# A change to a kernel

A Trainium2 kernel in Tile. Each change is traced through the code before it is run; then its result is given, and at the end why.

## The inputs

From the reference program:

~~~python
D_MODEL = 1024
BATCH = 1
SEQ = 1024
DEPTH = 1
CHUNK = 64
Q_BLOCK = 128
EPS = 1e-6
CONV_WIDTH = D_MODEL
CONV_KERNEL = 31
GLA_HEADS = 4
GLA_DK = D_MODEL // 2 // GLA_HEADS
GLA_DV = D_MODEL // GLA_HEADS
GLA_RANK = 16
GLA_GATE_NORM = 16.0
DIFF_HEADS = 8
DIFF_HD = D_MODEL // DIFF_HEADS // 2
DIFF_VD = 2 * DIFF_HD
FFN_HIDDEN = -(-8 * D_MODEL // (3 * 256)) * 256
IN_SPLITS = (
    CONV_WIDTH, CONV_WIDTH,
    GLA_HEADS * GLA_DK, GLA_HEADS * GLA_DK,
    GLA_HEADS * GLA_DV, GLA_HEADS * GLA_DV,
    GLA_RANK,
    DIFF_HEADS * 2 * DIFF_HD, DIFF_HEADS * 2 * DIFF_HD,
    DIFF_HEADS * DIFF_VD,
    D_MODEL, D_MODEL, D_MODEL,
)
IN_OFFSETS = tuple(sum(IN_SPLITS[:i + 1]) for i in range(len(IN_SPLITS) - 1))
IN_WIDTH = sum(IN_SPLITS)
kernel_name = 'hybrid_conv_gla_diffattn_streaming'
_first_inputs = setup_inputs
_narrow_inputs = setup_inputs
~~~

The reference program's inputs, by name, type and shape:

~~~text
x: float32 [1, 1024, 1024]
norm_mix_g: float32 [1, 1024]
w_in: float32 [1, 1024, 11280]
conv_dw: float32 [1, 31, 1024]
conv_ln_g: float32 [1, 1024]
conv_ln_b: float32 [1, 1024]
w_conv_out: float32 [1, 1024, 1024]
gla_wf_up: float32 [1, 16, 512]
gla_bf: float32 [1, 512]
gla_norm_g: float32 [1, 256]
diff_lq1: float32 [1, 64]
diff_lk1: float32 [1, 64]
diff_lq2: float32 [1, 64]
diff_lk2: float32 [1, 64]
diff_norm_g: float32 [1, 128]
w_out: float32 [1, 1024, 1024]
norm_ffn_g: float32 [1, 1024]
w_ffn_in: float32 [1, 1024, 5632]
w_ffn_out: float32 [1, 2816, 1024]
final_norm_g: float32 [1024]
~~~

## The kernel

This version passes the check below.

~~~python
import heapq
from collections import deque
import concourse.bass as bass
import concourse.tile as tile
from concourse import mybir
F32 = mybir.dt.float32
F32R = mybir.dt.float32r
U8 = mybir.dt.uint8
AF = mybir.ActivationFunctionType
ALU = mybir.AluOpType
AX = mybir.AxisListType
PSUM = bass.MemoryType.PSUM
DRAM = bass.MemoryType.DRAM
P = 128
S = 1024
D = 1024
KT = D // P
NT = S // P
HALF = 512
TAPS = 31
NH = 4
DK = 128
DV = 256
ND = 8
FT = 22
EPS = 1e-6
NEG = -3.0e38
LAMBDA_INIT = 0.2
O_VAL, O_GATE = 0, 1024
O_GQ, O_GK, O_GV, O_OG, O_F = 2048, 2560, 3072, 4096, 5120
O_DQ = 5136
O_DK, O_DV = O_DQ + 1024, O_DQ + 2048
O_MC, O_MG, O_MD = O_DQ + 3072, O_DQ + 4096, O_DQ + 5120
P_DW, P_MIX, P_LNG, P_LNB, P_BF, P_GN, P_DN = 0, 248, 256, 264, 272, 276, 278
P_END = 279
def units():
    out = []
    for h in range(NH):
        out += [("CV", 2 * h), ("A", h), ("V", h), ("CV", 2 * h + 1), ("OG", h)]
        if h < NH - 1:
            out += [("MG", h)]
    for j in range(ND // 2):
        out += [("DV", j), ("QK", 2 * j), ("MD", j), ("QK", 2 * j + 1)]
    out += [("MG", NH - 1)] + [("MC", u) for u in range(4)]
    out += [("PW", u) for u in range(4)]
    out += [("WO", u) for _ in range(2) for u in range(4)]
    for j in range(FT // 2):
        out += [("FG", j), ("FU", j)]
    out += [("FO", j) for j in range(FT // 2)]
    return out
UNITS = units()
CONV_RATE = 1.05
LAG = (3, 3, 3, 3, 4, 4, 4, 4)
SPACE = (2, 2, 2, 3, 3, 3, 4, 3)
SPACE_LAST = (1, 1, 1, 2, 2, 2, 3, 3)
def body(nc, tc, I, out):
    x_d, w_d, wf_d, wfup_d, par_d, lq_d, cst_d, msk_d, ffg_d, fng_d = I
    vec, act, pe, pool, sp = nc.vector, nc.scalar, nc.tensor, nc.gpsimd, nc.sync
    cpool = tc.alloc_tile_pool(name="cpool", bufs=1)
    big = tc.alloc_tile_pool(name="big", bufs=8)
    wp = tc.alloc_tile_pool(name="wp", bufs=2)
    dram = tc.alloc_tile_pool(name="dram", bufs=1, space=DRAM)
    ps = tc.alloc_tile_pool(name="ps", bufs=4, space=PSUM)
    yp = tc.alloc_tile_pool(name="yp", bufs=3)
    mix = tc.alloc_tile_pool(name="mix", bufs=1)
    y2 = lambda name: yp.tile([P, HALF], F32, tag="y2", name=name)
    s2 = lambda name: sp4.tile([P, HALF], F32, tag="s2", name=name, bufs=4)
    cst = cpool.tile([P, 2 * P + 8], F32, name="cst")
    par = cpool.tile([P, P_END], F32, name="par")
    msk = cpool.tile([P, P], U8, name="msk")
    sm = cpool.tile([P, 32], F32, name="sm")
    ident = cst[:, 0:P]
    one = cst[:, 2 * P:2 * P + 1].broadcast_to([P, P])
    ones = cst[:, P:2 * P]
    mhalf = cpool.tile([P, 8], F32, name="mhalf")
    vec.memset(mhalf, -0.5)
    c_d = dram.tile([KT, P, S], F32, name="c_d")
    s_d = dram.tile([P, S], F32, name="s_d")
    yg_d = dram.tile([2, P, S], F32, name="yg_d")
    gg_d = dram.tile([2, P, S], F32, name="gg_d")
    x2_d = dram.tile([NT, P, D], F32, name="x2_d")
    m_d = dram.tile([FT, P, S], F32, name="m_d")
    y_d = dram.tile([KT, P, S], F32, name="y_d")
    g_d = dram.tile([KT, P, S], F32, name="g_d")
    def bank():
        return ps.tile([P, HALF], F32, tag="pb", name="pb", bufs=4)
    def bank2():
        return ps.tile([P, 2 * HALF], F32, tag="sc", name="sc", bufs=2)
    def f(ap):
        return ap.bitcast(F32)
    def hilo(hi, lo, src):
        act.copy(hi, src)
        vec.tensor_tensor(out=lo, in0=src, in1=f(hi), op=ALU.subtract)
    def mm3(o, ah, al, bh, bl, start, stop, more=False):
        pe.matmul(o, ah, bh, start=start, stop=False, skip_group_check=more)
        pe.matmul(o, ah, bl, start=False, stop=False, skip_group_check=more)
        pe.matmul(o, al, bh, start=False, stop=stop, skip_group_check=more)
    def rstd(dst, ss, n, width):
        vec.tensor_scalar(out=dst, in0=ss, scalar1=1.0 / n, scalar2=EPS, op0=ALU.mult, op1=ALU.add)
        pool.tensor_tensor(out=dst, in0=dst, in1=mhalf[:, 0:width], op=ALU.pow)
    ready = deque()
    state = {"n": 0, "gen": None}
    def raw_half(i, hf):
        raw = wp.tile([P, 1024], F32, tag="wr", name="wr", bufs=2)
        sp.dma_start(raw, w_d[i, hf])
        return raw
    def operand(src):
        wh = wp.tile([P, HALF], F32R, tag="wh", name="wh", bufs=8)
        wl = wp.tile([P, HALF], F32R, tag="wl", name="wl", bufs=8)
        hilo(wh, wl, src)
        return wh, wl
    def pieces(i):
        w = []
        ready.append(w)
        for hf in range(2):
            raw = raw_half(i, hf)
            for q in range(2):
                w.append(operand(raw[:, q * HALF:(q + 1) * HALF]))
                yield
    def wfinish():
        if state["gen"] is not None:
            for _ in state["gen"]:
                pass
            state["gen"] = None
    def wstart():
        if state["n"] < len(UNITS) and UNITS[state["n"]][0] not in ("FG", "FU"):
            state["gen"] = pieces(state["n"])
            state["n"] += 1
    def wpiece():
        if state["gen"] is not None and next(state["gen"], 0) == 0:
            state["gen"] = None
    def unit():
        wfinish()
        if not ready:
            wstart()
            wfinish()
        w = ready.popleft()
        wstart()
        return w
    def wk(w, k, c=slice(0, 256)):
        return tuple(p[:, k % 2 * 256 + c.start:k % 2 * 256 + c.stop] for p in w[k // 2])
    events, clock = [], {"now": 0, "seq": 0, "conv": 0.0}
    convq = deque()
    def spawn(gen, after=0):
        clock["seq"] += 1
        heapq.heappush(events, (clock["now"] + after, clock["seq"], gen))
    def resume():
        due, _, gen = heapq.heappop(events)
        n = next(gen, None)
        if n is not None:
            clock["seq"] += 1
            heapq.heappush(events, (max(due, clock["now"]) + n, clock["seq"], gen))
    def taps(n):
        clock["conv"] = min(clock["conv"] + n, 2.0)
        while clock["conv"] >= 1.0 and convq:
            clock["conv"] -= 1.0
            if next(convq[0], None) is None:
                convq.popleft()
    def tick():
        if clock["now"] % 2 == 0:
            wpiece()
        clock["now"] += 1
        taps(CONV_RATE)
        while events and events[0][0] <= clock["now"]:
            resume()
    def run(gen):
        for _ in gen:
            tick()
    def drain():
        while events:
            clock["now"] = max(clock["now"], events[0][0])
            resume()
    def transposed(src, hh, hl, half, gcol):
        for k in range(KT):
            pt = bank()
            for t in range(4):
                pe.transpose(pt[:, t * P:(t + 1) * P], src[t][:, k * P:(k + 1) * P], ident)
            g = par[:, gcol + k:gcol + k + 1]
            act.activation(hh[half][k // 4][:, k % 4, :], pt, AF.Copy, scale=g)
            vec.scalar_tensor_tensor(out=hl[half][k // 4][:, k % 4, :], in0=pt, scalar=g, in1=f(hh[half][k // 4][:, k % 4, :]),
                                     op0=ALU.mult, op1=ALU.subtract)
            yield k
    def bigset(pool_, tag, name):
        t = {(i, p): [pool_.tile([P, 4, HALF], F32R, tag=tag, name=f"{name}{p}{i}{j}") for j in range(2)]
             for i in range(2) for p in range(2)}
        return [[t[i, p] for i in range(2)] for p in range(2)]
    def hk(hset, half, k, c=slice(0, HALF)):
        return hset[0][half][k // 4][:, k % 4, c], hset[1][half][k // 4][:, k % 4, c]
    def proj_t(w, c, half, hset):
        o = bank()
        for k in range(KT):
            mm3(o, *wk(w, k, slice(c * P, (c + 1) * P)), *hk(hset, half, k), k == 0, k == KT - 1)
            if k in (2, 5):
                yield
        return o
    def proj_n(w, t, hset):
        o = bank()
        for i in range(2):
            half, tt = t // 4, slice((t + i) % 4 * P, ((t + i) % 4 + 1) * P)
            for k in range(KT):
                mm3(o[:, i * 256:(i + 1) * 256], *hk(hset, half, k, tt), *wk(w, k), k == 0, k == KT - 1)
                if i * KT + k in (5, 10):
                    yield
        return o.rearrange("p (a b) -> p a b", a=2)
    def hs(half):
        return slice(half * HALF, (half + 1) * HALF)
    mskf = mix.tile([P, P], F32, tag="o4", name="mskf", bufs=2)
    sp.dma_start(mskf, msk_d)
    vec.tensor_copy(msk, mskf)
    q4 = lambda name="q4": mix.tile([P, S + 32], F32, tag="q4", name=name, bufs=10)
    hset = bigset(big, "big", "h")
    xs = [q4("xt")[:, 0:D] for _ in range(NT)]
    for t in range(4):
        sp.dma_start(xs[t], x_d[t])
    sp.dma_start(cst, cst_d)
    sp.dma_start(par, par_d)
    wf = mix.tile([P, KT, 16], F32, tag="h2", name="wf", bufs=10)
    sp.dma_start(wf, wf_d)
    wu3 = mix.tile([80, 512], F32, tag="h2", name="wu3", bufs=10)
    vec.memset(wu3, 0.0)
    wf3 = mix.tile([P, KT, 80], F32, tag="o4", name="wf3", bufs=2)
    vec.memset(wf3, 0.0)
    for j in range(3):
        pool.tensor_copy(wf3[:, :, 32 * j:32 * j + 16], wf)
        sp.dma_start(wu3[32 * j:32 * j + 16, :], wfup_d)
    wstart()
    wpiece()
    for t in range(4, NT):
        sp.dma_start(xs[t], x_d[t])
    def x_scale(t):
        junk = mix.tile([P, S], F32, tag="e4", name="junk", bufs=2)
        ss, r = sm[:, t:t + 1], sm[:, 8 + t:9 + t]
        act.activation(junk, xs[t], AF.Square, accum_out=ss)
        rstd(r, ss, D, 1)
        vec.tensor_scalar(out=xs[t], in0=xs[t], scalar1=r, scalar2=None, op0=ALU.mult)
    for t in range(4):
        x_scale(t)
    wfh = mix.tile([P, KT, 80], F32R, tag="g4", name="wfh", bufs=2)
    wfl = mix.tile([P, KT, 80], F32R, tag="g4", name="wfl", bufs=2)
    wf3h, wf3l = wfh, wfl
    hilo(wf3h, wf3l, wf3)
    for _ in transposed(xs[0:4], *hset, 0, P_MIX):
        pass
    wfinish()
    def x_rest():
        for t in range(4, NT):
            x_scale(t)
        yield 1
        for _ in transposed(xs[4:8], *hset, 1, P_MIX):
            if _ % 2:
                yield 1
    ws = q4("ws").bitcast(F32R)
    wu, sst = ws[0:80, 0:HALF], ws[:, HALF:2 * HALF]
    fl4 = q4("fl").bitcast(F32R)
    fl = [fl4[0:80, hs(i)] for i in range(2)]
    act.copy(wu, wu3)
    vec.tensor_tensor(out=wu[64:80], in0=wu3[64:80], in1=f(wu[64:80]), op=ALU.subtract)
    def low_rank(half):
        o = bank()[0:80, :]
        for k in range(KT):
            mm3(o, wf3h[:, k, :], wf3l[:, k, :], *hk(hset, half, k), k == 0, k == KT - 1)
        act.copy(fl[half], o)
        vec.tensor_tensor(out=fl[half][32:48], in0=o[32:48], in1=f(fl[half][32:48]), op=ALU.subtract)
        yield 0
    run(low_rank(0))
    spawn(x_rest(), 0)
    spawn(low_rank(1), 6)
    lq = mix.tile([P, 256], F32, tag="h2", name="lq", bufs=10)
    sp.dma_start(lq, lq_d)
    lam = cpool.tile([P, 8], F32, name="lam")
    lt = mix.tile([P, 128], F32, tag="jk", name="lt", bufs=1)
    for j in range(2):
        vec.tensor_tensor(out=lt[:, j * 64:(j + 1) * 64], in0=lq[:, j * 128:j * 128 + 64],
                          in1=lq[:, j * 128 + 64:j * 128 + 128], op=ALU.mult)
    vec.tensor_reduce(out=lam[:, 0:2], in_=lt.rearrange("p (a b) -> p a b", a=2), axis=AX.X, op=ALU.add)
    act.activation(lam[:, 2:4], lam[:, 0:2], AF.Exp)
    vec.tensor_tensor(out=lam[:, 4:5], in0=lam[:, 3:4], in1=lam[:, 2:3], op=ALU.subtract)
    vec.tensor_scalar(out=lam[:, 4:5], in0=lam[:, 4:5], scalar1=-LAMBDA_INIT, scalar2=None, op0=ALU.add)
    nlam = lam[:, 4:5]
    vec.tensor_scalar(out=lam[:, 5:6], in0=par[:, P_DN:P_DN + 1], scalar1=1.0 - LAMBDA_INIT, scalar2=None, op0=ALU.mult)
    dng = lam[:, 5:6]
    csum = q4("csum")[:, 0:S]
    def conv_taps(ct, up, acc):
        for j in range(TAPS):
            w = par[:, P_DW + ct * TAPS + j:P_DW + ct * TAPS + j + 1]
            if j == 0:
                vec.tensor_scalar(out=acc, in0=up[:, j:j + S], scalar1=w, scalar2=None, op0=ALU.mult)
            else:
                vec.scalar_tensor_tensor(out=acc, in0=up[:, j:j + S], scalar=w, in1=acc, op0=ALU.mult, op1=ALU.add)
            yield 1
        sp.dma_start(c_d[ct], acc)
        if ct == 0:
            vec.tensor_copy(csum, acc)
        else:
            vec.tensor_tensor(out=csum, in0=csum, in1=acc, op=ALU.add)
        if ct == KT - 1:
            sp.dma_start(s_d, csum)
    def conv_unit(ct):
        w = unit()
        up, acc = q4("up"), q4("acc")
        vec.memset(up[:, 0:TAPS - 1], 0.0)
        for half in range(2):
            o = yield from proj_t(w, 1, half, hset)
            sg = y2("sg")
            act.activation(sg, o, AF.Sigmoid)
            yield
            o = yield from proj_t(w, 0, half, hset)
            vec.tensor_tensor(out=up[:, TAPS - 1 + half * HALF:TAPS - 1 + (half + 1) * HALF], in0=o, in1=sg, op=ALU.mult)
            yield
        convq.append(conv_taps(ct, up, acc[:, 0:S]))
    e4 = lambda name: mix.tile([P, S], F32, tag="e4", name=name, bufs=2)
    h2 = lambda name, dt=F32R: mix.tile([P, HALF], dt, tag="h2", name=name, bufs=10)
    G = {}
    def decay(h):
        yield from ()
        t1, t2 = e4("t1"), e4("t2")
        b = par[:, P_BF + h:P_BF + h + 1]
        for half in range(2):
            o = bank()
            pe.matmul(o, wu[:, h * DK:(h + 1) * DK], fl[half], start=True, stop=True)
            act.activation(t1[:, hs(half)], o, AF.Abs, bias=b)
            vec.tensor_scalar(out=t2[:, hs(half)], in0=o, scalar1=b, scalar2=0.0, op0=ALU.add, op1=ALU.min)
        act.activation(t1, t1, AF.Exp, scale=-1.0)
        act.activation(t1, t1, AF.Ln, bias=1.0)
        vec.tensor_tensor(out=t2, in0=t2, in1=t1, op=ALU.subtract)
        v3 = lambda a: a.rearrange("p (n c) -> p n c", n=NT)
        for n in range(NT):
            vec.tensor_tensor_scan(out=v3(t1)[:, n, :], data0=one, data1=v3(t2)[:, n, :], initial=0.0,
                                   op0=ALU.mult, op1=ALU.add)
        dec = mix.tile([P, 16], F32, tag="dec", name="dec", bufs=2)
        act.activation(dec[:, 0:8], v3(t1)[:, :, 63], AF.Exp, scale=1.0 / 16)
        vec.tensor_tensor(out=v3(t2), in0=v3(t1), in1=v3(t1)[:, :, 63:64].broadcast_to([P, NT, P]), op=ALU.subtract)
        act.activation(dec[:, 8:16], v3(t2)[:, :, 127], AF.Exp, scale=1.0 / 16)
        act.activation(t1, t2, AF.Exp, scale=1.0 / 16)
        act.activation(t2, t2, AF.Exp, scale=-1.0 / 16)
        G[h] = {"ep": t1, "em": t2, "dec": dec}
    def gla_qk(h):
        w = unit()
        g = G[h]
        qh, ql, kh, kl = (q4(n).bitcast(F32R) for n in ("qh", "ql", "kh", "kl"))
        g["q"], g["k"], g["kn"] = (qh, ql), (kh, kl), []
        for half in range(2):
            o = yield from proj_t(w, 0, half, hset)
            raw = h2("qraw", F32)
            vec.scalar_tensor_tensor(out=raw, in0=o, scalar=DK ** -0.5, in1=g["ep"][:, hs(half)], op0=ALU.mult, op1=ALU.mult)
            hilo(qh[:, hs(half)], ql[:, hs(half)], raw)
            yield
        for half in range(2):
            o = yield from proj_t(w, 1, half, hset)
            raw = h2("kraw", F32)
            vec.tensor_tensor(out=raw, in0=o, in1=g["em"][:, hs(half)], op=ALU.mult)
            hilo(kh[:, hs(half)], kl[:, hs(half)], raw)
            spawn(gla_kn(g, raw), 3)
            yield
        spawn(gla_att(h), 4)
    def gla_kn(g, raw):
        pt = bank()
        for t in range(4):
            pe.transpose(pt[:, t * P:(t + 1) * P], raw[:, t * P:(t + 1) * P], ident)
        nh, nl = h2("knh"), h2("knl")
        hilo(nh, nl, pt)
        g["kn"].append((nh, nl))
        yield from ()
    def gla_v(h):
        w = unit()
        vh = mix.tile([P, NT, DV], F32R, tag="v8", name="vh", bufs=3)
        vl = mix.tile([P, NT, DV], F32R, tag="v8", name="vl", bufs=3)
        G[h]["v"] = (vh, vl)
        for t in range(0, NT, 2):
            o = yield from proj_n(w, t, hset)
            hilo(vh[:, t:t + 2, :], vl[:, t:t + 2, :], o)
            yield
        spawn(gla_core(h), 2)
    g4 = lambda name: mix.tile([P, S], F32, tag="g4", name=name, bufs=2)
    def gla_og(h):
        w = unit()
        G[h]["gate"] = [g4("gate"), g4("gate")]
        for c in range(2):
            for half in range(2):
                o = yield from proj_t(w, c, half, hset)
                act.activation(G[h]["gate"][c][:, hs(half)], o, AF.Silu)
                yield
        if h == NH - 1:
            spawn(gla_out(h), 16)
    def gla_mg(h):
        w = unit()
        if h == NH - 1:
            for c in range(2):
                for half in range(2):
                    o = yield from proj_t(w, c, half, hset)
                    sg = y2("sgg")
                    act.activation(sg, o, AF.Sigmoid)
                    sp.dma_start(gg_d[c, :, hs(half)], sg)
                    yield
            return
        if h + 1 < NH:
            spawn(decay(h + 1), 2)
        for c in range(2):
            for half in range(2):
                o = yield from proj_t(w, c, half, hset)
                sg = h2("sgm", F32)
                act.activation(sg, o, AF.Sigmoid)
                gt = G[h]["gate"][c][:, hs(half)]
                vec.tensor_tensor(out=gt, in0=gt, in1=sg, op=ALU.mult)
                G[h].setdefault("out", {})
                yield
        spawn(gla_out(h), 2)
    zs = q4("zs")
    z2, sf = zs[:, 0:HALF], [zs[:, HALF + i * DV:HALF + (i + 1) * DV] for i in range(2)]
    vec.memset(z2, 0.0)
    def gla_att(h):
        (qh, ql), (kh, kl) = G[h]["q"], G[h]["k"]
        G[h]["att"] = []
        for grp in range(2):
            at = bank()
            for p in range(4):
                t = slice((grp * 4 + p) * P, (grp * 4 + p + 1) * P)
                mm3(at[:, p * P:(p + 1) * P], kh[:, t], kl[:, t], qh[:, t], ql[:, t], True, True)
            a3 = lambda a: a.rearrange("p (n c) -> p n c", n=4)
            vec.copy_predicated(a3(z2), msk.unsqueeze(1).broadcast_to([P, 4, P]), a3(at))
            ah, al = h2("ah"), h2("al")
            hilo(ah, al, z2)
            G[h]["att"].append((ah, al))
            yield 2
    def gla_core(h):
        g = G[h]
        (qh, ql), (kh, kl), (vh, vl), dec = g["q"], g["k"], g["v"], g["dec"]
        on = []
        g["on"] = on
        sh, sl = sst[:, 0:DV], sst[:, DV:2 * DV]
        ss = mix.tile([P, 8], F32, tag="ss", name="ss", bufs=2)
        rs = mix.tile([P, 8], F32, tag="rs", name="rs", bufs=2)
        for grp in range(2):
            ah, al = g["att"][grp]
            oo = bank2().rearrange("p (n v) -> p n v", n=4)
            nh, nl = g["kn"][grp]
            o4 = mix.tile([P, 4, DV], F32, tag="o4", name="o4", bufs=2)
            for p in range(4):
                pp = grp * 4 + p
                t = slice(pp * P, (pp + 1) * P)
                c = slice(p * P, (p + 1) * P)
                mm3(oo[:, p, :], ah[:, c], al[:, c], vh[:, pp, :], vl[:, pp, :], True, pp == 0)
                if pp:
                    mm3(oo[:, p, :], qh[:, t], ql[:, t], sh, sl, False, True)
                if pp < NT - 1:
                    u = bank()[:, 0:DV]
                    mm3(u, nh[:, c], nl[:, c], vh[:, pp, :], vl[:, pp, :], True, True)
                    ec = dec[:, pp:pp + 1]
                    el = dec[:, 8 + pp:9 + pp]
                    ecn = dec[:, pp + 1:pp + 2]
                    if pp == 0:
                        act.activation(sf[0], u, AF.Copy, scale=el)
                    else:
                        vec.scalar_tensor_tensor(out=sf[1], in0=sf[0], scalar=ec, in1=u, op0=ALU.mult, op1=ALU.add)
                        act.activation(sf[0], sf[1], AF.Copy, scale=el)
                    act.activation(sh, sf[0], AF.Copy, scale=ecn)
                    vec.scalar_tensor_tensor(out=sl, in0=sf[0], scalar=ecn, in1=f(sh), op0=ALU.mult, op1=ALU.subtract)
                yield 3 if pp else 5
            for p in range(4):
                act.activation(o4[:, p, :], oo[:, p, :], AF.Square, accum_out=ss[:, grp * 4 + p:grp * 4 + p + 1])
            rstd(rs[:, grp * 4:grp * 4 + 4], ss[:, grp * 4:grp * 4 + 4], DV, 4)
            for p in range(4):
                act.activation(o4[:, p, :], oo[:, p, :], AF.Copy, scale=rs[:, grp * 4 + p:grp * 4 + p + 1])
            on.append(o4)
            yield 1
    def gla_out(h):
        g = G[h]
        for grp in range(2):
            o4 = g["on"][grp]
            for v in range(2):
                pt = bank()
                for p in range(4):
                    pe.transpose(pt[:, p * P:(p + 1) * P], o4[:, p, v * P:(v + 1) * P], ident)
                y = y2("y")
                vec.scalar_tensor_tensor(out=y, in0=pt, scalar=par[:, P_GN + v:P_GN + v + 1],
                                         in1=g["gate"][v][:, hs(grp)], op0=ALU.mult, op1=ALU.mult)
                sp.dma_start((yg_d[v] if h == NH - 1 else y_d[2 * h + v])[:, hs(grp)], y)
                yield 1
        del G[h]
    A = {}
    def diff_qk(h):
        w = unit()
        a = A.setdefault(h, {})
        q0, q1, k0, k1, kl = (q4(n).bitcast(F32R) for n in ("q0", "q1", "k0", "k1", "klo"))
        a.update(q=(q0, q1), k=(k0, k1), kl=kl)
        L, H = slice(0, 64), slice(64, 128)
        for half in range(2):
            c = hs(half)
            o = yield from proj_t(w, 0, half, hset)
            raw = h2("qraw", F32)
            act.activation(raw, o, AF.Copy, scale=0.125)
            act.copy(q0[L, c], raw[L])
            act.copy(q1[H, c], raw[H])
            vec.tensor_tensor(out=q0[H, c], in0=raw[L], in1=f(q0[L, c]), op=ALU.subtract)
            vec.tensor_tensor(out=q1[L, c], in0=raw[H], in1=f(q1[H, c]), op=ALU.subtract)
            yield
        for half in range(2):
            c = hs(half)
            o = yield from proj_t(w, 1, half, hset)
            act.copy(k0[L, c], o[L])
            act.copy(k1[H, c], o[H])
            act.copy(k0[H, c], o[L])
            act.copy(k1[L, c], o[H])
            vec.tensor_tensor(out=kl[L, c], in0=o[L], in1=f(k0[L, c]), op=ALU.subtract)
            vec.tensor_tensor(out=kl[H, c], in0=o[H], in1=f(k1[H, c]), op=ALU.subtract)
            yield
        spawn(diff_core(h), 2)
    def diff_v(j):
        w = unit()
        vs = [mix.tile([P, NT, 2, P], F32R, tag="v8", name="dv", bufs=3) for _ in range(2)]
        for i in range(2):
            A.setdefault(2 * j + i, {})["v"] = vs[i]
        for t in range(0, NT, 2):
            o = yield from proj_n(w, t, hset)
            for i in range(2):
                hilo(vs[i][:, t:t + 2, 0, :], vs[i][:, t:t + 2, 1, :], o[:, :, i * P:(i + 1) * P])
            yield
    def diff_m(j):
        w = unit()
        for c in range(2):
            gt = g4("dgate")
            A.setdefault(2 * j + c, {})["gate"] = gt
            for half in range(2):
                o = yield from proj_t(w, c, half, hset)
                act.activation(gt[:, hs(half)], o, AF.Sigmoid)
                yield
    def diff_core(h):
        a = A[h]
        osb = mix.tile([P, NT, P], F32, tag="o4", name="osb", bufs=2)
        ss = mix.tile([P, 8], F32, tag="ss", name="ss", bufs=2)
        rs = mix.tile([P, 8], F32, tag="rs", name="rs", bufs=2)
        r0 = mix.tile([P, 8], F32, tag="r0", name="r0", bufs=2)
        def softmax(qb):
            n = (qb + 1) * P
            t = slice(qb * P, (qb + 1) * P)
            st_ = mix.tile([P, 8], F32, tag="st", name="st", bufs=4)
            p0 = e4("p")
            if n <= HALF:
                s2 = bank2().rearrange("p (a b) -> p a b", a=2)
                sc = [s2[:, i, 0:n] for i in range(2)]
            else:
                sc = [bank2()[:, 0:n], bank2()[:, 0:n]]
            for i in range(2):
                L = slice(64 * i, 64 * i + 64)
                for b in range((n + HALF - 1) // HALF):
                    c = slice(b * HALF, min(n, (b + 1) * HALF))
                    pe.matmul(sc[i][:, c], a["q"][i][:, t], a["k"][i][:, c], start=True, stop=False)
                    pe.matmul(sc[i][:, c], a["q"][i][L, t], a["kl"][L, c], start=False, stop=True)
                if n > HALF:
                    vec.memset(sc[i][0:64, n - 64:n], NEG)
                    vec.tensor_reduce(out=st_[:, i:i + 1], in_=sc[i], axis=AX.X, op=ALU.max, negate=True)
            if n <= HALF:
                vec.memset(s2[0:64, :, n - 64:n], NEG)
                vec.tensor_reduce(out=st_[:, 0:2], in_=s2[:, :, 0:n], axis=AX.X, op=ALU.max, negate=True)
            for i in range(2):
                act.activation((p0[:, 0:n], sc[1])[i], sc[i], AF.Exp, bias=st_[:, i:i + 1],
                               accum_out=st_[:, 2 + i:3 + i])
            vec.reciprocal(st_[:, 4:6], st_[:, 2:4])
            vec.tensor_scalar(out=st_[:, 6:7], in0=st_[:, 2:3], scalar1=st_[:, 5:6], scalar2=nlam,
                              op0=ALU.mult, op1=ALU.mult)
            vec.scalar_tensor_tensor(out=p0[:, 0:n], in0=sc[1], scalar=st_[:, 6:7], in1=p0[:, 0:n],
                                     op0=ALU.mult, op1=ALU.add)
            return p0, st_
        def turn(qb, pd):
            nk = qb + 1
            parts = []
            for g0 in range(0, nk, 4):
                m = min(4, nk - g0)
                pt = bank()
                for i in range(m):
                    pe.transpose(pt[:, i * P:(i + 1) * P], pd[:, (g0 + i) * P:(g0 + i + 1) * P], ident)
                th, tl = h2("th"), h2("tl")
                hilo(th[:, 0:m * P], tl[:, 0:m * P], pt[:, 0:m * P])
                parts.append((th, tl))
            return parts
        def values(qb, parts, st_):
            ov = bank()
            nk = qb + 1
            for k in range(nk):
                th, tl = parts[k // 4]
                c = slice(k % 4 * P, (k % 4 + 1) * P)
                pe.matmul(ov[:, 0:2 * P], th[:, c], a["v"][:, k].rearrange("p a b -> p (a b)"), start=k == 0, stop=False)
                pe.matmul(ov[:, 0:P], tl[:, c], a["v"][:, k, 0, :], start=False, stop=k == nk - 1)
            r = st_[:, 4:5]
            act.activation(osb[:, qb, :], ov[:, 0:P], AF.Copy, scale=r)
            vec.scalar_tensor_tensor(out=osb[:, qb, :], in0=ov[:, P:2 * P], scalar=r, in1=osb[:, qb, :],
                                     op0=ALU.mult, op1=ALU.add)
            jk = mix.tile([P, P], F32, tag="jk", name="jk", bufs=1)
            act.activation(jk, osb[:, qb, :], AF.Square, accum_out=ss[:, qb:qb + 1])
        pend, parts, plan = {}, {}, []
        def first(i):
            pend[i] = softmax(i)
        def second(i):
            parts[i] = turn(i, pend[i][0])
        def third(i):
            values(i, parts.pop(i), pend.pop(i)[1])
        at = 0
        for i in range(NT):
            plan += [(at, first, i), (at + LAG[i], second, i), (at + LAG[i] + 2, third, i)]
            at += (SPACE if h < ND - 1 else SPACE_LAST)[i]
        now = 0
        for t, fn, i in sorted(plan, key=lambda e: e[0]):
            if t > now:
                yield t - now
                now = t
            fn(i)
        yield 1
        rstd(rs, ss, P, 8)
        yield 2
        vec.tensor_tensor(out=osb, in0=osb, in1=rs.unsqueeze(2).broadcast_to([P, NT, P]), op=ALU.mult)
        yield 2
        for half in range(2):
            pt = bank()
            for t in range(4):
                pe.transpose(pt[:, t * P:(t + 1) * P], osb[:, half * 4 + t, :], ident)
            y = y2("y")
            vec.scalar_tensor_tensor(out=y, in0=pt, scalar=dng, in1=a["gate"][:, hs(half)], op0=ALU.mult, op1=ALU.mult)
            if h < 6:
                yg = y2("yg")
                sp.dma_start(yg, y_d[h, :, hs(half)])
                vec.tensor_tensor(out=y, in0=y, in1=yg, op=ALU.add)
            sp.dma_start(y_d[h, :, hs(half)], y)
            yield 1
        del A[h]
    def conv_gate(u):
        w = unit()
        for c in range(2):
            for half in range(2):
                if (u, c, half) == (3, 1, 1):
                    spawn(conv_split(0), 1)
                o = yield from proj_t(w, c, half, hset)
                sg = y2("sgc")
                act.activation(sg, o, AF.Sigmoid)
                sp.dma_start(g_d[2 * u + c, :, hs(half)], sg)
                yield
    PARTS = ((0, 1, 4, 5), (2, 3, 6, 7))
    def part(ap, i):
        return ap.rearrange("p (a q c) -> p a q c", a=2, q=2)[:, :, i, :]
    def pair(ap):
        return ap.rearrange("p (a c) -> p a c", a=2)
    def conv_norm(cs):
        csum = b4("csum")
        sp.dma_start(csum, s_d)
        for ct in range(KT):
            if ct % 2 == 0:
                c2 = keep.tile([P, 2, S], F32, tag="kb", name="c")
            sp.dma_start(c2[:, ct % 2, :], c_d[ct])
            cs.append(c2[:, ct % 2, :])
        mean = bank2()
        for half in range(2):
            pe.matmul(mean[:, hs(half)], ones, csum[:, hs(half)], start=True, stop=True)
        yield 2
        var = b4("var")
        for ct in range(KT):
            vec.tensor_tensor(out=cs[ct], in0=cs[ct], in1=mean, op=ALU.subtract)
            if ct == 0:
                act.activation(var, cs[ct], AF.Square)
            else:
                sq = b4("sq")
                act.activation(sq, cs[ct], AF.Square)
                vec.tensor_tensor(out=var, in0=var, in1=sq, op=ALU.add)
            yield 1 + ct % 2
        yield 2
        vs = bank()
        for t in range(NT):
            pe.matmul(vs[:, t:t + 1], var[:, t * P:(t + 1) * P], ones[:, 0:1], start=True, stop=True)
        rs = b4("rs")[:, 0:8]
        rstd(rs, vs[:, 0:8], 1, 8)
        yield 2
        rb = bank2()
        for t in range(NT):
            pe.matmul(rb[:, t * P:(t + 1) * P], rs[:, t:t + 1].broadcast_to([P, P]), ident, start=True, stop=True)
        yield 1
        for half in range(2):
            for ct in range(KT):
                c = part(cs[ct], half)
                vec.tensor_tensor(out=c, in0=c, in1=part(rb, half), op=ALU.mult)
                act.activation(c, c, AF.Silu, bias=par[:, P_LNB + ct:P_LNB + ct + 1],
                               scale=par[:, P_LNG + ct:P_LNG + ct + 1])
                if ct % 2:
                    yield 1
    uset = [[None, None], [None, None]]
    def conv_split(half):
        for p in range(2):
            uset[p][half] = [big.tile([P, 4, HALF], F32R, tag="big", name=f"u{p}{half}{j}") for j in range(2)]
        for ct in range(KT):
            uh, ul = hk(uset, half, ct)
            hilo(pair(uh), pair(ul), part(us[ct], half))
            if ct % 4 == 3:
                yield 1
    mixing = {"A": gla_qk, "V": gla_v, "OG": gla_og, "MG": gla_mg, "CV": conv_unit,
              "QK": diff_qk, "DV": diff_v, "MD": diff_m, "MC": conv_gate}
    spawn(decay(0), 9)
    late, us = {}, []
    for kind, i in UNITS:
        if kind not in mixing:
            break
        if kind == "QK" and i == 1:
            while convq:
                taps(1)
        for _ in mixing[kind](i):
            tick()
            if kind == "MC" and not events and not late:
                mix.release()
                sp4 = tc.alloc_tile_pool(name="sp4", bufs=4)
                keep = tc.alloc_tile_pool(name="keep", bufs=8)
                tail = tc.alloc_tile_pool(name="tail", bufs=8)
                b4 = lambda name: tail.tile([P, S], F32, tag="b4", name=name, bufs=9)
                late["tail"] = tail
                spawn(conv_norm(us))
    drain()
    spawn(conv_split(1))
    yset = bigset(keep, "kb", "y")
    def pointwise(u):
        w = unit()
        for half in range(2):
            for c in range(2):
                k = 2 * u + c
                sg, yb = s2("sg"), s2("yb")
                sp.dma_start(pair(sg), part(g_d[k], half))
                sp.dma_start(pair(yb), part(y_d[k], half))
                if k >= 6:
                    gg, yg = y2("gg"), y2("yg")
                    sp.dma_start(pair(gg), part(gg_d[k - 6], half))
                    sp.dma_start(pair(yg), part(yg_d[k - 6], half))
                    vec.tensor_tensor(out=gg, in0=gg, in1=yg, op=ALU.mult)
                    vec.tensor_tensor(out=yb, in0=yb, in1=gg, op=ALU.add)
                o = yield from proj_t(w, c, half, uset)
                vec.tensor_tensor(out=sg, in0=o, in1=sg, op=ALU.mult)
                vec.tensor_tensor(out=yb, in0=yb, in1=sg, op=ALU.add)
                hilo(*hk(yset, half, k), yb)
                yield
    for u in range(4):
        run(pointwise(u))
    B = {}
    x2 = {}
    ffg = b4("ffg")
    sp.dma_start(ffg, ffg_d)
    def block(name, pool_, tag):
        B[name] = [pool_.tile([P, 4, HALF], F32R, tag=tag, name=f"b{name}{p}") for p in range(2)]
    def ffn_norm(t):
        xt = x2.pop(t)
        sp.dma_start(x2_d[t], xt)
        xn = b4("xn")
        ssc, rc = sm[:, 16 + t:17 + t], sm[:, 24 + t:25 + t]
        act.activation(xn, xt, AF.Square, accum_out=ssc)
        rstd(rc, ssc, D, 1)
        vec.scalar_tensor_tensor(out=xn, in0=xt, scalar=rc, in1=ffg, op0=ALU.mult, op1=ALU.mult)
        yield 2
        tt = slice(t % 4 * P, (t % 4 + 1) * P)
        v4 = lambda a: a.rearrange("p (k c) -> p k c", k=4)
        v4f = lambda a: a.bitcast(F32)
        def put(name, src):
            hilo(B[name][0][:, :, tt], B[name][1][:, :, tt], v4(src))
        pts = []
        for g in range(2):
            pt = bank()
            for k in range(4):
                pe.transpose(pt[:, k * P:(k + 1) * P], xn[:, (4 * g + k) * P:(4 * g + k + 1) * P], ident)
            pts.append(pt)
        old = lambda name, p: f(B[name][p][:, :, tt])
        if t < 4:
            put("11", pts[0])
            put("21", pts[1])
            return
        u, v = b4("u"), b4("v")
        t1, t2_, r12, t3 = u[:, hs(0)], u[:, hs(1)], v[:, hs(0)], v[:, hs(1)]
        vec.tensor_tensor(out=v4(t1), in0=v4(pts[0]), in1=old("11", 0), op=ALU.subtract)
        vec.tensor_tensor(out=v4(t1), in0=v4(t1), in1=old("11", 1), op=ALU.subtract)
        act.copy(r12, pts[0])
        put("T1", t1)
        yield 0
        vec.tensor_tensor(out=t2_, in0=pts[1], in1=t1, op=ALU.subtract)
        put("T2", t2_)
        yield 0
        put("22", pts[1])
        vec.tensor_tensor(out=t3, in0=pts[1], in1=r12, op=ALU.subtract)
        put("T3", t3)
    def out_proj(half, u):
        w = unit()
        for j in range(0, 4, 2):
            if u == 0:
                for t in PARTS[half][j:j + 2]:
                    x2[t] = b4("x2")
                    sp.dma_start(x2[t], x_d[t])
            o = bank()
            for i in range(2):
                tt = slice((j + i) * P, (j + i + 1) * P)
                for k in range(KT):
                    mm3(o[:, i * 256:(i + 1) * 256], *hk(yset, half, k, tt), *wk(w, k), k == 0, k == KT - 1)
                    if i * KT + k in (5, 10):
                        yield
            for i in range(2):
                t = PARTS[half][j + i]
                xx = x2[t][:, u * 256:(u + 1) * 256]
                vec.tensor_tensor(out=xx, in0=xx, in1=o[:, i * 256:(i + 1) * 256], op=ALU.add)
                if u == 3:
                    spawn(ffn_norm(t), i)
            yield
    for name in ("11", "21", "22", "T1"):
        block(name, big, "big")
    for half in range(2):
        if half:
            for name in ("T2", "T3"):
                block(name, keep, "kb")
        for u in range(4):
            run(out_proj(half, u))
    NU = FT
    first = state["n"]
    block("T4", keep, "kb")
    raw1 = keep.tile([P, 4, HALF], F32, tag="kb", name="raw1")
    for hf in range(2):
        sp.dma_start(raw1[:, 2 * hf:2 * hf + 2, :], w_d[first + 1, hf])
    def lefts(n):
        if n == 1:
            a11, a21, a12, a22 = (raw1[:, i, :] for i in range(4))
        else:
            r0 = raw_half(first + n, 0)
            r1 = raw_half(first + n, 1)
            a11, a21, a12, a22 = r0[:, 0:HALF], r0[:, HALF:], r1[:, 0:HALF], r1[:, HALF:]
        def comb(name, a, b, op):
            o = s2(name)
            vec.tensor_tensor(out=o, in0=a, in1=b, op=op)
            return o
        s_ = {}
        p = None
        while True:
            p = yield operand(s_[p]) if p is not None else None
            if p in (0, 3, 5):
                s_[p] = {0: a11, 3: a12, 5: a22}[p]
            elif p == 1:
                s_[1] = comb("s1", a21, a22, ALU.add)
            elif p == 2:
                s_[2] = comb("s2", s_[1], a11, ALU.subtract)
            elif p == 4:
                s_[4] = comb("s3", a11, a21, ALU.subtract)
            else:
                s_[6] = comb("s4", a12, s_[2], ALU.subtract)
    order = [(0, 0), (0, 3), (1, 0), (1, 3), (0, 1), (1, 1), (0, 2), (1, 2), (0, 4), (1, 4), (0, 6), (0, 5)]
    for n in range(1, NU):
        if n + 1 < NU:
            order.append((n + 1, 0))
        order += [(n, 5), (n, 6)]
        if n + 1 < NU:
            order += [(n + 1, p) for p in range(1, 5)]
    right = ("11", "T1", "T2", "21", "T3", "T4", "22")
    gens, made, chain, sg = {}, {}, {}, {}
    nxt = [0]
    def make():
        if nxt[0] < len(order):
            n, p = order[nxt[0]]
            nxt[0] += 1
            if n not in gens:
                gens[n] = lefts(n)
                next(gens[n])
            made[n, p] = gens[n].send(p)
    def finish(n, i, k, add=None, src=None):
        gate = n % 2 == 0
        key = (n // 2, i, k)
        if add is not None:
            t = (y2 if len(fbs) == 0 else m2 if gate else c2)("t")
            vec.tensor_tensor(out=t, in0=src, in1=add, op=ALU.add)
            src = t
        if gate:
            sg[key] = t if add is not None else m2("t")
            act.activation(sg[key], src, AF.Silu)
        else:
            t = sg.pop(key)
            vec.tensor_tensor(out=t, in0=src, in1=t, op=ALU.mult)
            sp.dma_start(m_d[2 * (n // 2) + i, :, hs(k)], t)
    def copy(src):
        c = (c2 if fbs else y2)("c")
        act.copy(c, src)
        return c
    fbs = []
    c2 = lambda name: fbs[0].tile([P, HALF], F32, tag="c2", name=name, bufs=6)
    m2 = lambda name: fbs[0].tile([P, HALF], F32, tag="m2", name=name, bufs=8)
    def t4_block():
        for k in range(4):
            u, v = c2("u"), c2("v")
            for o, p in ((u, 0), (v, 1)):
                vec.tensor_tensor(out=o, in0=f(B["21"][p][:, k, :]), in1=f(B["T2"][p][:, k, :]), op=ALU.subtract)
            vec.tensor_tensor(out=u, in0=u, in1=v, op=ALU.add)
            hilo(B["T4"][0][:, k, :], B["T4"][1][:, k, :], u)
            yield 1
    for _ in range(4):
        make()
    for at, (n, p) in enumerate(order):
        if at == 4:
            drain()
            tail.release()
            fbs.append(tc.alloc_tile_pool(name="fb", bufs=1))
            spawn(t4_block(), 2)
        if len(made) < 7:
            make()
        if at > 4 and len(made) < 7:
            make()
        if p == 0:
            ab = bank2()
            chain[n] = {"a": ab[:, 0:HALF], "b": ab[:, HALF:]}
        ch = chain[n]
        if p == 3:
            ch["c"] = bank()
        o = ch["abacaab"[p]]
        wh, wl = made.pop((n, p))
        bh, bl = B[right[p]]
        fresh = p in (0, 1, 3)
        for k in range(4):
            kk = slice(k * P, (k + 1) * P)
            mm3(o, wh[:, kk], wl[:, kk], bh[:, k, :], bl[:, k, :], fresh and k == 0, k == 3, not fresh)
            if k % 2:
                tick()
        if p == 0:
            ch["p1"] = copy(o)
        elif p == 2:
            ch["u2"] = copy(o)
        elif p == 3:
            finish(n, 0, 0, ch["p1"], o)
        elif p == 4:
            ch["u3"] = copy(o)
            finish(n, 1, 1, ch["u3"], ch["b"])
        elif p == 5:
            finish(n, 1, 0, None, o)
        elif p == 6:
            finish(n, 0, 1, ch["u2"], o)
    state["n"] = first + NU
    for p in (fbs[0], keep, sp4):
        p.release()
    fc = tc.alloc_tile_pool(name="fc", bufs=1)
    x3 = [fc.tile([P, D], F32, tag="x3", name="x3", bufs=NT) for _ in range(NT)]
    fng = fc.tile([P, D], F32, tag="fng", name="fng")
    last = FT // 2 - 1
    def load_mid(j):
        raw = fc.tile([P, 2, S], F32, tag="mr", name="mr", bufs=2)
        mh = big.tile([P, 2, S], F32R, tag="big", name="mh")
        ml = big.tile([P, 2, S], F32R, tag="big", name="ml")
        for c in range(2):
            sp.dma_start(raw[:, c, :], m_d[2 * j + c])
            for half in range(2):
                hilo(mh[:, c, hs(half)], ml[:, c, hs(half)], raw[:, c, hs(half)])
                yield 2
        mids[j] = (mh, ml)
    mids = {}
    def ffn_out(j):
        w = unit()
        mh, ml = mids.pop(j)
        if j < last:
            spawn(load_mid(j + 1), 1)
        for t in range(NT):
            tt = slice(t * P, (t + 1) * P)
            for half in range(2):
                o = bank()
                for c in range(2):
                    mm3(o, mh[:, c, tt], ml[:, c, tt], *w[2 * c + half], c == 0, c == 1)
                xx = x3[t][:, hs(half)]
                vec.tensor_tensor(out=xx, in0=xx, in1=o, op=ALU.add)
                yield
            if j == last:
                xn = fc.tile([P, D], F32, tag="xn", name="xn", bufs=3)
                ssc, rc = sm[:, t:t + 1], sm[:, 8 + t:9 + t]
                act.activation(xn, x3[t], AF.Square, accum_out=ssc)
                rstd(rc, ssc, D, 1)
                vec.scalar_tensor_tensor(out=xn, in0=x3[t], scalar=rc, in1=fng, op0=ALU.mult, op1=ALU.mult)
                sp.dma_start(out[t], xn)
    for _ in load_mid(0):
        pass
    for t in range(NT):
        sp.dma_start(x3[t], x2_d[t])
    sp.dma_start(fng, fng_d)
    for j in range(FT // 2):
        run(ffn_out(j))
        drain()
    for p in (fc, yp, ps, dram, wp, big, cpool):
        p.release()
def _arrays(inputs):
    import numpy as np
    a = {k: np.asarray(v) for k, v in inputs.items()}
    w_in, w_pw, w_out = a["w_in"][0], a["w_conv_out"][0], a["w_out"][0]
    w_fi, w_fo = a["w_ffn_in"][0], a["w_ffn_out"][0]
    def ktiles(w, cols):
        return np.concatenate([w[:, c:c + n].reshape(KT, P, n) for c, n in cols], axis=2).transpose(1, 0, 2)
    w = np.empty((len(UNITS), 2, P, 1024), np.float32)
    for i, (kind, j) in enumerate(UNITS):
        if kind == "FO":
            w[i] = w_fo[j * 256:(j + 1) * 256].reshape(2, P, 1024)
            continue
        pair = {"A": (O_GQ, O_GK), "CV": (O_VAL, O_GATE), "QK": (O_DQ, O_DK)}
        wide = {"V": O_GV, "OG": O_OG, "MG": O_MG, "DV": O_DV, "MD": O_MD, "MC": O_MC}
        if kind in pair:
            u = ktiles(w_in, [(o + j * P, P) for o in pair[kind]])
        elif kind in wide:
            u = ktiles(w_in, [(wide[kind] + j * 256, 256)])
        elif kind in ("FG", "FU"):
            u = ktiles(w_fi, [((kind == "FU") * FT * P + j * 256, 256)])
        else:
            u = ktiles(w_pw if kind == "PW" else w_out, [(j * 256, 256)])
        if kind in ("FG", "FU"):
            u = u.reshape(P, 2, 4, 2, P).transpose(0, 1, 3, 2, 4)
        w[i] = u.reshape(P, 2, 1024).transpose(1, 0, 2)
    def chan(v):
        return v.reshape(-1, P).T
    dw = a["conv_dw"][0].T.reshape(KT, P, TAPS).transpose(1, 0, 2).reshape(P, KT * TAPS)
    lq = np.concatenate([a[n][0] for n in ("diff_lq1", "diff_lk1", "diff_lq2", "diff_lk2")])
    par = np.concatenate([dw] + [chan(a[n][0]) for n in ("norm_mix_g", "conv_ln_g", "conv_ln_b",
                                                         "gla_bf", "gla_norm_g", "diff_norm_g")], axis=1)
    cst = np.concatenate([np.eye(P, dtype=np.float32), np.full((P, P), 1.0 / D, np.float32), np.ones((P, 8), np.float32)], axis=1)
    msk = np.triu(np.ones((P, P), np.float32))
    arrays = {
        "x_dram": a["x"].reshape(NT, P, D),
        "w_dram": w,
        "wf_dram": w_in[:, O_F:O_F + 16].reshape(KT, P, 16).transpose(1, 0, 2),
        "wfup_dram": a["gla_wf_up"][0],
        "par_dram": par,
        "lq_dram": np.broadcast_to(lq, (P, 256)),
        "cst_dram": cst,
        "msk_dram": msk,
        "ffg_dram": np.broadcast_to(a["norm_ffn_g"][0], (P, D)),
        "fng_dram": np.broadcast_to(a["final_norm_g"], (P, D)),
    }
    return {k: np.ascontiguousarray(v) for k, v in arrays.items()}
def _program(arrays):
    import concourse.bacc as bacc
    nc = bacc.Bacc("TRN2", target_bir_lowering=False, num_devices=1, dynamic_dma_scratch_size=1024)
    ins = [nc.dram_tensor(n, v.shape, mybir.dt.from_np(v.dtype), kind="ExternalInput").ap() for n, v in arrays.items()]
    out = nc.dram_tensor("out_0_dram", (NT, P, D), F32, kind="ExternalOutput").ap()
    with tile.TileContext(nc) as tc:
        body(nc, tc, ins, out)
    return nc
def kernel(**inputs):
    from concourse.bass_utils import run_bass_kernel_spmd
    arrays = _arrays(inputs)
    nc = _program(arrays)
    r = run_bass_kernel_spmd(nc, [arrays], core_ids=[0])
    return r.results[0]["out_0_dram"].reshape(1, S, D)
~~~

## The check

Each version is built for the chip and then run in the instruction-level simulator with its race detector on. The run must end, and the outputs must be finite and agree with the reference within bounds. A version can fail by a data race, a semaphore race, a deadlock, NaN or inf, wrong values, a read of memory that it has not written, or a refusal by the build. The simulator fills memory that was never written with NaN and refuses most reads of bytes that still belong to an earlier tile. Tile gives a tile its slot at its first write; tiles of one tag take their slots in the order in which the code first writes them, while other ready work may be reordered; a deadlock over slots is found when the kernel is built.

## Change 1, to the kernel above

~~~diff
--- before.py
+++ after.py
@@ -50,6 +50,9 @@
     return out
 UNITS = units()
 CONV_RATE = 1.05
+NORM_LAG = 2
+AHEAD0, AHEAD = 4, 7
+T4_AT, T4_STEP = 3, 3
 LAG = (3, 3, 3, 3, 4, 4, 4, 4)
 SPACE = (2, 2, 2, 3, 3, 3, 4, 3)
 SPACE_LAST = (1, 1, 1, 2, 2, 2, 3, 3)
@@ -746,7 +749,7 @@
         act.activation(xn, xt, AF.Square, accum_out=ssc)
         rstd(rc, ssc, D, 1)
         vec.scalar_tensor_tensor(out=xn, in0=xt, scalar=rc, in1=ffg, op0=ALU.mult, op1=ALU.mult)
-        yield 2
+        yield NORM_LAG
         tt = slice(t % 4 * P, (t % 4 + 1) * P)
         v4 = lambda a: a.rearrange("p (k c) -> p k c", k=4)
         v4f = lambda a: a.bitcast(F32)
@@ -836,13 +839,14 @@
                 s_[4] = comb("s3", a11, a21, ALU.subtract)
             else:
                 s_[6] = comb("s4", a12, s_[2], ALU.subtract)
-    order = [(0, 0), (0, 3), (1, 0), (1, 3), (0, 1), (1, 1), (0, 2), (1, 2), (0, 4), (1, 4), (0, 6), (0, 5)]
+    order = [(0, 0), (0, 3), (1, 0), (1, 3), (0, 1), (1, 1), (0, 2), (1, 2), (0, 4), (1, 4), (0, 6), (1, 6), (0, 5)]
     for n in range(1, NU):
         if n + 1 < NU:
             order.append((n + 1, 0))
-        order += [(n, 5), (n, 6)]
+        order += [(n, 5), (n, 6)] if n > 1 else [(n, 5)]
         if n + 1 < NU:
             order += [(n + 1, p) for p in range(1, 5)]
+    order[-8:] = [(NU - 2, 5), (NU - 1, 1), (NU - 1, 2), (NU - 2, 6), (NU - 1, 4), (NU - 1, 3), (NU - 1, 5), (NU - 1, 6)]
     right = ("11", "T1", "T2", "21", "T3", "T4", "22")
     gens, made, chain, sg = {}, {}, {}, {}
     nxt = [0]
@@ -882,7 +886,26 @@
                 vec.tensor_tensor(out=o, in0=f(B["21"][p][:, k, :]), in1=f(B["T2"][p][:, k, :]), op=ALU.subtract)
             vec.tensor_tensor(out=u, in0=u, in1=v, op=ALU.add)
             hilo(B["T4"][0][:, k, :], B["T4"][1][:, k, :], u)
-            yield 1
+            yield T4_STEP
+    mids, x3 = {}, {}
+    def load_mid(j):
+        raw = keep.tile([P, 2, S], F32, tag="kb", name="mr")
+        mh = big.tile([P, 2, S], F32R, tag="big", name="mh")
+        ml = big.tile([P, 2, S], F32R, tag="big", name="ml")
+        mids[j] = (mh, ml)
+        for c in range(2):
+            sp.dma_start(raw[:, c, :], m_d[2 * j + c])
+        yield 2
+        for c in range(2):
+            for half in range(2):
+                hilo(mh[:, c, hs(half)], ml[:, c, hs(half)], raw[:, c, hs(half)])
+                yield 2
+    def load_x3(*ts):
+        for t in ts:
+            x = keep.tile([P, 2, D], F32, tag="kb", name="x3")
+            for i in range(2):
+                sp.dma_start(x[:, i, :], x2_d[t + i])
+                x3[t + i] = x[:, i, :]
     for _ in range(4):
         make()
     for at, (n, p) in enumerate(order):
@@ -890,10 +913,10 @@
             drain()
             tail.release()
             fbs.append(tc.alloc_tile_pool(name="fb", bufs=1))
-            spawn(t4_block(), 2)
-        if len(made) < 7:
+            spawn(t4_block(), T4_AT)
+        if len(made) < (AHEAD0 if at < 12 else AHEAD):
             make()
-        if at > 4 and len(made) < 7:
+        if at > 4 and len(made) < (AHEAD0 if at < 12 else AHEAD):
             make()
         if p == 0:
             ab = bank2()
@@ -910,6 +933,17 @@
             mm3(o, wh[:, kk], wl[:, kk], bh[:, k, :], bl[:, k, :], fresh and k == 0, k == 3, not fresh)
             if k % 2:
                 tick()
+        if n == NU - 1:
+            if p == 1:
+                spawn(load_mid(0), 1)
+                load_x3(0)
+            elif p == 2:
+                load_x3(2, 4)
+            elif p == 4:
+                load_x3(6)
+        if nxt[0] == len(order) and len(made) < 4 and state["n"] < first + NU:
+            state["n"] = first + NU
+            wstart()
         if p == 0:
             ch["p1"] = copy(o)
         elif p == 2:
@@ -923,24 +957,12 @@
             finish(n, 1, 0, None, o)
         elif p == 6:
             finish(n, 0, 1, ch["u2"], o)
-    state["n"] = first + NU
-    for p in (fbs[0], keep, sp4):
-        p.release()
+    drain()
+    fbs[0].release()
     fc = tc.alloc_tile_pool(name="fc", bufs=1)
-    x3 = [fc.tile([P, D], F32, tag="x3", name="x3", bufs=NT) for _ in range(NT)]
     fng = fc.tile([P, D], F32, tag="fng", name="fng")
+    sp.dma_start(fng, fng_d)
     last = FT // 2 - 1
-    def load_mid(j):
-        raw = fc.tile([P, 2, S], F32, tag="mr", name="mr", bufs=2)
-        mh = big.tile([P, 2, S], F32R, tag="big", name="mh")
-        ml = big.tile([P, 2, S], F32R, tag="big", name="ml")
-        for c in range(2):
-            sp.dma_start(raw[:, c, :], m_d[2 * j + c])
-            for half in range(2):
-                hilo(mh[:, c, hs(half)], ml[:, c, hs(half)], raw[:, c, hs(half)])
-                yield 2
-        mids[j] = (mh, ml)
-    mids = {}
     def ffn_out(j):
         w = unit()
         mh, ml = mids.pop(j)
@@ -962,15 +984,10 @@
                 rstd(rc, ssc, D, 1)
                 vec.scalar_tensor_tensor(out=xn, in0=x3[t], scalar=rc, in1=fng, op0=ALU.mult, op1=ALU.mult)
                 sp.dma_start(out[t], xn)
-    for _ in load_mid(0):
-        pass
-    for t in range(NT):
-        sp.dma_start(x3[t], x2_d[t])
-    sp.dma_start(fng, fng_d)
     for j in range(FT // 2):
         run(ffn_out(j))
         drain()
-    for p in (fc, yp, ps, dram, wp, big, cpool):
+    for p in (fc, keep, sp4, yp, ps, dram, wp, big, cpool):
         p.release()
 def _arrays(inputs):
     import numpy as np
~~~

### Trace

1. The diff, hunk by hunk.
- Constants: `NORM_LAG = 2`, `AHEAD0, AHEAD = 4, 7`, `T4_AT, T4_STEP = 3, 3`.
- `ffn_norm`: `yield NORM_LAG`, the same value 2.
- `order`: (1,6) moves up before (0,5), and is dropped from the n = 1 trip. The last eight entries are rewritten. This touches tags `wr`, `s2`, `wh`, `wl` and the `ab` chains in tag `sc`.
- `t4_block`: steps of 3. New `load_mid` takes `kb` for raw and `big` for mh and ml. New `load_x3` puts x3 in four `kb` tiles.
- Product loop: look-ahead 4 until `at` 12, then 7. Loads are spawned at n = 21, and `wstart()` is called early.
- After the loop: `drain()`, only `fb` released, `fng` loaded in `fc`, and the old loads removed.
- End: `keep` and `sp4` released after `fc`.

2. Is `order` still a complete list? NU = 22. The n = 20 trip gives (21,0), (20,5), (20,6), (21,1), (21,2), (21,3), (21,4), and the n = 21 trip gives (21,5), (21,6). The last eight are therefore (20,5), (20,6), (21,1) to (21,6). The replacement holds the same eight pairs: (20,5), (21,1), (21,2), (20,6), (21,4), (21,3), (21,5), (21,6). (1,6) appears once, since n = 1 adds only `[(n, 5)]`. Nothing is lost or doubled.

3. Do the sums stay right? `"abacaab"[p]` puts 0, 2, 4, 5 in a and 1, 6 in b, with 3 in c. Product 4 must read b before 6 adds to it. (1,4) is before (1,6), (20,4) before (20,6), and (21,4) before (21,6). In a, the order 0, 2, 4, 5 holds for 20 and 21. (21,3) uses only `ch["p1"]` and its own bank. For the gates, (0,6) precedes (1,6), and (20,6) precedes (21,6), so `sg.pop(key)` finds its key. The values close.

4. Is T4 whole before (0,5)? (0,5) is now index 12. `t4_block` is spawned at `at` 4 with delay 3, and its pieces are written at ticks 3, 6, 9 and 12. Each product makes two ticks (`if k % 2`), so index 12 starts 16 ticks on. All four pieces are traced first.

5. Do the `wr` slots survive the new tail order? `raw_half` uses `tag="wr"`, `bufs=2`, and `lefts(n)` for n other than 1 takes both: r0 holds a11 and a21, r1 holds a12 and a22. `make()` follows `order`, and `gens[n] = lefts(n); next(gens[n])` traces both loads at (n,0).
A middle trip, n = 10: the code makes (11,0), (10,5), (10,6), (11,1). r0(11) takes the slot of r0(10), whose last read was at (10,4). r1(11) waits until r1(10) is let go, after a22 in (10,5) and a12 in (10,6), where `comb("s4", a12, s_[2], ALU.subtract)` runs. (11,0) needs only a11, which is in r0(11). (11,1) needs a22 of r1(11) but stands after (10,6). This closes.
The first trips: n = 1 reads `raw1` from `keep`, and (2,0) comes after (0,5) and (0,6), the last reads of raw 0. This closes too.

6. The same for the last trip. The made order is (21,0), (20,5), (21,1), (21,2), (20,6).
- At (21,0) the loads of r0(21) and r1(21) are traced. r1(21) can have a slot only after r1(20) is released.
- r1(20) is last read at (20,6): `a12` in `comb("s4", ...)`. Product 6 of n = 20 has not been formed earlier, because `lefts` forms s_[6] only when 6 is sent.
- At (21,1), `comb("s1", a21, a22, ALU.add)` reads a22 = `r1[:, HALF:]` of r1(21). It is traced before the comb of (20,6).
So s1(21) waits for the load of r1(21), which waits for the release of r1(20), which waits for s4(20).

7. Could the scheduler lift s4(20) over s1(21), since its inputs a12(20) and s_[2] are ready? Both outputs come from `s2(name)`, tag `s2`, `bufs=4`. Tiles of one tag are first written in code order: s1(21), then s2(21), then s4(20). The first write of s4(20) must therefore follow that of s1(21). The ring is closed: s4(20) after s1(21), s1(21) after the load of r1(21), that load after s4(20). Four buffers do not help, as the order, not the count, binds. In code order on VectorE it is also a ring: the Trainium skill's PSUM page says the VectorE queue is strict FIFO, so s4(20) behind a waiting s1(21) never starts.

8. Could r1(21) take another slot? r0(20) frees after (20,4), where a11 and a21 are read last, but r0(21) is the earlier first write of tag `wr` and takes it. r0(21) is itself held by (21,1), (21,2) and (21,4). With two slots, r1(21) has only that of r1(20). The ring stands, and no look-ahead value changes it, since `made` follows `order` whatever its depth.

9. Remaining places, look-ahead: `made` starts at 4, one is popped per step and at least one is made while entries remain, so every pop finds its pair. With at most 7 ready plus the one in use, `wh` with 8 buffers fits. The early `wstart()` needs `len(made) < 4`, and its four pieces add to at most three, so it fits. Its guard `state["n"] < first + NU` goes false after one call.

10. `kb` has 8 buffers: T2, T3 and T4 take 6, and raw1 is done after (1,5) and (1,6). Two are free for mr(0) and x3(0). T2 ends with (21,2), then the two tiles of `load_x3(2, 4)` follow. T3 ends with (21,4), then `load_x3(6)`. `big` has 8: the first mh and ml are traced after (21,1), when "11" and T1 have had their last reads. These orders fit. m_d[0] and m_d[1] were stored by n = 1, and x2_d by `ffn_norm` before `tail` was released.

11. PSUM `sc` has 2 buffers: chain 21 needs chain 19 done, whose (19,6) is before (21,0). Chains 20 and 21 then hold both pairs. a and b are separate 2 KiB banks, so a fresh start in one does not clear the other's bits, by the skill's PSUM page. `fc` loses x3 and mr and keeps fng and three xn, so space falls there. The release order fc, keep, sp4, yp follows the reverse of allocation.

12. Weighing: values, T4, PSUM, `kb` and `big` close. The rewritten `order[-8:]` places (21,1), which needs r1(21), before (20,6), the last reader of r1(20), with two `wr` slots and one ordered `s2` tag. That wait is circular on every schedule that keeps tag order. The forecast is a deadlock over slots, found when the kernel is built, before any instruction runs.

Verdict before the run: it deadlocks (chance of passing: 4 in 100).

### Result

The version deadlocked.

~~~text
DeadlockException: Deadlock detected!
Tile wr_16212 (needed by I-16213, InstDMACopy from kernel.py::108) is waiting for a slot of tag 'wr' (without tag= or offset=, a tile's tag is its name) of pool 'wp' (bufs=2); all of that tag's slots are held by wr_16067, wr_16210.
Tile x3_16413 (needed by I-16414, InstDMACopy from kernel.py::907) is waiting for a slot of tag 'kb' of pool 'keep' (bufs=8); all of that tag's slots are held by bT20_12636, bT21_12637, bT30_12638, bT31_12639, bT40_13222, bT41_13223, x3_16390, x3_16410.
If the tiles on a line above must be live at the same time, raise bufs= for their tag or give some of them another tag.
  line 1049, in kernel: nc = _program(arrays)
  line 1043, in _program: with tile.TileContext(nc) as tc:
~~~

## Trying a fix

Steps 6 to 8 found this ring: wr_16212 is r1(21), wr_16067 is r1(20), wr_16210 is r0(21). x3_16413, the second tile of load_x3(2, 4), follows: bT20_12636 and bT21_12637 wait for (21,2). Making (20,6) before (21,1) supplies the release.

~~~diff
--- before.py
+++ after.py
@@ -847,5 +847,5 @@
         if n + 1 < NU:
             order += [(n + 1, p) for p in range(1, 5)]
-    order[-8:] = [(NU - 2, 5), (NU - 1, 1), (NU - 1, 2), (NU - 2, 6), (NU - 1, 4), (NU - 1, 3), (NU - 1, 5), (NU - 1, 6)]
+    order[-8:] = [(NU - 2, 5), (NU - 2, 6), (NU - 1, 1), (NU - 1, 2), (NU - 1, 4), (NU - 1, 3), (NU - 1, 5), (NU - 1, 6)]
     right = ("11", "T1", "T2", "21", "T3", "T4", "22")
     gens, made, chain, sg = {}, {}, {}, {}
~~~

Both last reads of r1(20) are now made before s1(21), as in the middle trips, so r1(21) gets its slot; (21,2) can then free T2 for the x3 tiles. Chains a and b keep their order, and product 4 still precedes 3 at the end. No tile or space is added. The risk is a fault the deadlock hid in the early FO weights, the shared kb and big slots, or fc; the counts there fit. Chance of passing: 88 in 100.

The patched version passed the check.

The patched version passed, so the ring is gone and the check found no second fault behind it; it was not run on a chip. The patch cures the fault. It gives up the place that the change gave product (20,6), after (21,2), and keeps the rest, (21,4) before (21,3) included. The run tests the patched version whole: no separate proof falls to the T4 steps, the look-ahead or the early loads.

## Why change 1 failed

What decides is the check's rule that tiles of one tag are first written in code order. It fixes s4(20) behind s1(21) in tag `s2`, while the code's `bufs=2` for `wr` leaves the second load of n = 21 only the slot that s4(20) must free. `make()` takes its pairs from `order`, so a new product order is also a new order of loads and combinations. Before the change, `order` had (20,6) ahead of (21,1), and every read of n = 20's raw tiles was traced before the first use of the next second load.

On a chip. The build stops while the instructions are being ordered, so no program exists and nothing reaches a chip.

The trace in hindsight. Step 6 decided it, and step 7 closed the ring by tag order. False steps:
- Step 3, "uses only `ch["p1"]` and its own bank": `finish` for (21,3) also pops a gate tile from `sg`, written at (20,3).
- Step 9, "at least one is made while entries remain": at `at` 0 `made` already holds 4, so none is made; the pairs still suffice.
- Step 10, "T2 ends with (21,2), then the two tiles of `load_x3(2, 4)` follow": the message shows `x3_16410` holding a slot beside both T2 tiles, so one did not wait for T2.

The patched version shows that the T4 steps, the look-ahead, the early loads and the rest of the new order pass together. It leaves open whether product (20,6) could stand after (21,2) if its combination were made earlier.

To carry over. When a generation order is changed along with a consumption order, replay the first writes of the order-bound tags against the slots of the raw tiles they read. A later unit's load must not wait on a read that tag order holds behind a consumer of that load.
